# A change to a kernel

A Trainium2 kernel in raw Bass. Each change is traced through the code before it is run; then its result is given, and at the end why.

## The inputs

From the reference program:

~~~python
D_MODEL = 1024
BATCH = 1
SEQ = 512
DEPTH = 2
EPS = 1e-6
MLSTM_HEADS = 4
MLSTM_HEAD_DIM = 128
MLSTM_WIDTH = MLSTM_HEADS * MLSTM_HEAD_DIM
MLSTM_CHUNK = 128
CONV_GROUPS = 4
CONV_CH = D_MODEL // 2
CONV_K = 3
IN0_WIDTH = 4 * MLSTM_WIDTH + 2 * MLSTM_HEADS + 3 * CONV_CH
MIX0_WIDTH = MLSTM_WIDTH + CONV_CH
SB_HEADS = 16
SB_HEAD_DIM = D_MODEL // SB_HEADS
SB_BLOCK = 128
PEER_HEADS = 8
PEER_NKEYS = 128
PEER_EXPERTS = PEER_NKEYS * PEER_NKEYS
PEER_QDIM = 256
PEER_HALF = PEER_QDIM // 2
PEER_TOPK = 16
PEER_TOKEN_BLOCK = 128
kernel_name = "hybrid_mlstm_conv_stickbreak_peer"
_drawn_inputs = setup_inputs
def setup_inputs(seed: int = 0) -> dict:
    key = jax.random.key(seed)
    ks = iter(jax.random.split(key, 40))
    nrm = lambda shape, s: jax.random.normal(next(ks), shape, jnp.float32) * s
    gain = lambda n: 1.0 + 0.02 * jax.random.normal(next(ks), (n,), jnp.float32)
    D = D_MODEL
    inp = {}
    inp["x"] = nrm((BATCH, SEQ, D), 1.0)
    inp["c"] = nrm((BATCH, D), 1.0)
    inp["l0_ada_w"] = nrm((D, 6 * D), 0.2 * D ** -0.5)
    inp["l0_ada_b"] = nrm((6 * D,), 0.01)
    inp["l0_norm_mix"] = gain(D)
    inp["l0_w_in"] = nrm((D, IN0_WIDTH), D ** -0.5)
    inp["l0_b_igate"] = nrm((MLSTM_HEADS,), 0.5)
    inp["l0_b_fgate"] = jnp.linspace(3.0, 6.0, MLSTM_HEADS, dtype=jnp.float32) + nrm((MLSTM_HEADS,), 0.1)
    inp["l0_conv_w"] = nrm((CONV_K, CONV_CH), CONV_K ** -0.5)
    inp["l0_mlstm_norm"] = gain(MLSTM_WIDTH)
    inp["l0_w_out"] = nrm((MIX0_WIDTH, D), MIX0_WIDTH ** -0.5)
    inp["l0_norm_ffn"] = gain(D)
    inp["l0_peer_wq"] = nrm((D, PEER_HEADS * PEER_QDIM), D ** -0.5)
    inp["l0_peer_k1"] = nrm((PEER_NKEYS, PEER_HALF), PEER_HALF ** -0.5)
    inp["l0_peer_k2"] = nrm((PEER_NKEYS, PEER_HALF), PEER_HALF ** -0.5)
    inp["l0_peer_u"] = nrm((PEER_EXPERTS, D), D ** -0.5)
    inp["l0_peer_v"] = nrm((PEER_EXPERTS, D), PEER_HEADS ** -0.5)
    inp["l1_ada_w"] = nrm((D, 6 * D), 0.2 * D ** -0.5)
    inp["l1_ada_b"] = nrm((6 * D,), 0.01)
    inp["l1_norm_mix"] = gain(D)
    inp["l1_w_qkv"] = nrm((D, 3 * D), D ** -0.5)
    inp["l1_q_norm"] = gain(SB_HEAD_DIM)
    inp["l1_k_norm"] = gain(SB_HEAD_DIM)
    inp["l1_w_out"] = nrm((D, D), D ** -0.5)
    inp["l1_norm_ffn"] = gain(D)
    inp["l1_peer_wq"] = nrm((D, PEER_HEADS * PEER_QDIM), D ** -0.5)
    inp["l1_peer_k1"] = nrm((PEER_NKEYS, PEER_HALF), PEER_HALF ** -0.5)
    inp["l1_peer_k2"] = nrm((PEER_NKEYS, PEER_HALF), PEER_HALF ** -0.5)
    inp["l1_peer_u"] = nrm((PEER_EXPERTS, D), D ** -0.5)
    inp["l1_peer_v"] = nrm((PEER_EXPERTS, D), PEER_HEADS ** -0.5)
    return inp
def setup_inputs(seed=0):
    import zlib
    import numpy as np
    out = dict(_drawn_inputs(seed))
    spreads = {}
    factors = {'l0_b_igate': 43.312,
     'l0_mlstm_norm': 2.868,
     'l1_ada_b': 2.75,
     'l1_norm_mix': 3.281,
     'l1_q_norm': 6.577,
     'l1_k_norm': 6.454,
     'l1_norm_ffn': 10.156}
    for name, (base, spread) in spreads.items():
        noise = np.random.default_rng([zlib.crc32(name.encode()), seed]).standard_normal(out[name].shape)
        drawn = base * np.exp(spread * noise) if base else spread * noise
        out[name] = __import__('jax').numpy.asarray(drawn.astype(out[name].dtype))
    for name, factor in factors.items():
        out[name] = (out[name] * factor).astype(out[name].dtype)
    return out
~~~

## The kernel

This version passes the check below. Parts that the changes do not touch are left out, as marked.

~~~python
from contextlib import ExitStack
import concourse.bass as bass
from concourse import mybir
F32 = mybir.dt.float32
F32R = mybir.dt.float32r
BF16 = mybir.dt.bfloat16
U32 = mybir.dt.uint32
ALU = mybir.AluOpType
ACT = mybir.ActivationFunctionType
AX_X = mybir.AxisListType.X
ds = bass.ds
P = 128
SEQ = 512
D = 1024
DC = D // P
EPS = 1e-6
CH = SEQ // P
HEADS = 4
SB_HEADS = 16
HD = D // SB_HEADS
# ... lines 21 to 28 left out
QUAD = 4
FETCHED = P
DENSE_T = SEQ - FETCHED
DENSE_C = DENSE_T // P
PICKS = PH * TOPK
U_ROWS, V_ROWS = 4, 4
# ... lines 35 to 56 left out
def dot_beside(v):
    i, r = divmod(v - 2, V_DOT_EVERY)
    return U_DOTS + i if r == 0 and 0 <= i < PICKS - U_DOTS else None
Z_AT = V_DOT_EVERY * (PICKS - U_DOTS - 1) + 4
assert Z_AT < Z_HALF
# ... lines 62 to 65 left out
MASKED = -1.0e30
HEADS_FROM = 13
ADA_FROM = 6
NO_SIGN = 0x7FFFFFFF
N_IN = 29
N_OUT = DC
# ... lines 72 to 75 left out
OUT0 = IN0 + N_IN
WQ0 = OUT0 + N_OUT
# ... lines 78 to 80 left out
WQ1 = OUT1 + N_OUT
# ... lines 82 to 85 left out
OUTP = (OUT0, OUT1)
RING = 4
LEAD = 3
ADA = 6 * DC
def evacuators():
    dense = "a" * NKEYS + "n" * (NKEYS - DC) + "d" * DC
    layer = "d" * N_OUT + "a" * N_WQ + dense
    return "a" * N_IN + layer + "a" * N_QKV + layer
COUNTS = {"scores": N_WQ, "sc": N_WQ, "ranked": N_WQ, "gate_arg": 1, "gate_exp": 1, "ex": 3, "ex_tp": 3,
          "exT": 5, "hot": QUADS, "one": QUADS, "one_lo": QUADS, "gate_lo": 1, "g_mm": QUADS, "g_hi": QUADS, "g_out": QUADS, "stored0": 16 * PIECES * ((STORED + 1) // 2), "stored1": 16 * PIECES * (STORED // 2), "picked": 2,
          "h_rows": 1, "h_copied": 1, "v_row": 16 * PICKS // V_ROWS, "dotted": PICKS, "z_gel": 2,
          "added": PICKS, "acc": DENSE_C - 1, "y_rows": 2 * DENSE_C, "turned": DC,
          "gel_stored": 16 * (NKEYS // 4 - 1), "unit0": 16 * NKEYS // UNIT - 16, "unit1": 16 * NKEYS // UNIT, "product": NKEYS, "a_hi": NKEYS,
          "acted": NKEYS}
NORMS = ("n0", "f0", "n1", "f1")
NORM_COUNTS = {"sq": DC, "acc": DC, "var": 1, "std": 1, "root": 1, "rstd": 1, "y": DC, "hi": DC, "lo": DC}
BY_VECTOR = {"n0": 0, "f0": DC - 1, "n1": DC // 2, "f1": DC - 1}
SHIFT = {"n0": (0, 0), "f0": (0, 3 * DC), "n1": (1, 0), "f1": (1, 3 * DC)}
def counted(layer):
# ... lines 105 to 116 stand in the diff
def emptied(kind, t):
    return EVAC[:t + 1].count(kind)
def build(nc, stream, x_t, c, ada, ada_b, gains, gate_b, conv_w, mnorm, keys, qk_norm, u0, v0, u1, v1, out_t):
    ctx = ExitStack()
    base = -(-nc.sbuf_base // 64) * 64
    limit = nc.sbuf_usable_end
    place = [base]
    def sb(name, shape, dt=F32):
        size = mybir.dt.size(dt)
        for n in shape[1:]:
            size *= n
        t = nc.alloc_sbuf_tensor_at(name, shape, dt, offset=place[0])
        place[0] += -(-size // 64) * 64
        assert place[0] <= limit, (name, place[0], limit)
        return t
    ident = sb("ident", [P, P])
    identb = sb("identb", [P, P], BF16)
    ones = sb("ones", [P, P])
    mean = sb("mean", [P, 1])
    root_mean = sb("root_mean", [P, CH])
    halfones = sb("halfones", [P, P])
# ... lines 138 to 144 stand in the diff
    gain = sb("gain", [P, 4, DC])
    scol = sb("scol", [P, 4, DC])
    g1p = sb("g1p", [P, 4, DC])
    gateb = sb("gateb", [HEADS, 2])
    convw = sb("convw", [P, HEADS, 3])
    mnormc = sb("mnormc", [P, HEADS])
    qkn = sb("qkn", [P, 2])
    keysT = sb("keysT", [P, 2, 2, NKEYS])
    cvec = sb("cvec", [P, D])
    adacol = sb("adacol", [P, 2])
    grant = sb("grant", [P, 1])
    hot_at = place[0]
    ada_w = sb("ada_w", [P, 2, D])
    raw = sb("raw", [P, RING, D])
    w_hi = sb("w_hi", [P, RING, D], F32R)
    w_lo = sb("w_lo", [P, RING, D], F32R)
    xT = sb("xT", [P, DC, SEQ])
    h_hi_at = place[0]
    h_hi = sb("h_hi", [P, DC, SEQ], F32R)
# ... lines 164 to 169 stand in the diff
    sq = sb("sq", [P, 2, SEQ])
    acc = sb("acc", [P, SEQ])
    hw = sb("hw", [P, DC, SEQ])
    assert place[0] <= limit
    place[0] = arena
    qT = sb("qT", [P, HEADS, SEQ])
    kT = sb("kT", [P, HEADS, SEQ])
    vT = sb("vT", [P, HEADS, SEQ])
    oT = sb("oT", [P, HEADS, SEQ])
    temp_at = place[0]
    cbT = sb("cbT", [P, HEADS, SEQ])
    ccT = sb("ccT", [P, HEADS, SEQ])
    chT = sb("chT", [P, HEADS, SEQ])
    rrow = sb("rrow", [HEADS, CH, P])
    mrow = sb("mrow", [HEADS, CH, P])
    iwrow = sb("iwrow", [HEADS, CH, P])
    emrow = sb("emrow", [HEADS, CH, P])
    wrow = rrow
    v_nat = sb("v_nat", [P, CH, 2 * P])
    k_nat = sb("k_nat", [P, CH - 1, P])
    state = sb("state", [P, CH - 1, 2 * P])
    gcols = sb("gcols", [P, 2, CH, HEADS])
# ... lines 192 to 199 stand in the diff
    li = sb("li", [HEADS, CH, P])
    lf = sb("lf", [HEADS, CH, P])
    t1 = sb("t1", [HEADS, CH, P])
    scanb = sb("scanb", [HEADS, 2, CH, P + P // 2])
    scanm = sb("scanm", [HEADS, 2, CH, P + P // 2])
    assert place[0] <= temp_at + 3 * HEADS * SEQ * 4
    place[0] = arena
    aq = sb("aq", [P, DC, SEQ])
    ak = sb("ak", [P, DC, SEQ])
    av = sb("av", [P, CH, D])
    work_at = place[0]
# ... lines 211 to 215 left out
    assert place[0] <= arena + 64 * KB
    place[0] = work_at
# ... lines 218 to 224 left out
    place[0] = arena
    ada_out = sb("ada_out", [P, ADA_SPARE, D])
    place[0] = arena + 64 * KB
    ada_mid = sb("ada_mid", [P, ADA_SPARE, D])
    place[0] = arena
    sc = sb("sc", [P, N_WQ, CH, NKEYS])
    place[0] = arena
    pick = sb("pick", [P, TOPK, CH * PH, TOPK])
    place[0] = arena + N_WQ * SEQ * 4
# ... lines 234 to 244 left out
    ranked_end = place[0]
    place[0] = arena + N_WQ * SEQ * 4
# ... lines 247 to 249 left out
    place[0] = ranked_end
    assert place[0] <= limit - 4 * SEQ * 4
    place[0] = arena
# ... lines 253 to 258 left out
    place[0] = max(place[0], ranked_end)
# ... lines 260 to 264 left out
    assert place[0] <= limit - 4 * DENSE_T * 4 - (limit % 64)
    place[0] = arena
    y_rows = sb("y_rows", [P, DENSE_C, D])
    place[0] = hot_at
    plane = sb("plane", [P, 2, QUAD, 2, NKEYS], F32R)
    gel_at = limit - 4 * DENSE_T * 4 - (limit % 64)
    place[0] = gel_at
    gel = sb("gel", [P, 4, DENSE_T])
    place[0] = arena
    gates = sb("gates", [P, 2, STORED, UNIT, BATCH])
    gin = sb("gin", [P, 2, UNIT, DENSE_T])
    place[0] = arena + 2 * NKEYS * BATCH * 4
    a_hi = sb("a_hi", [P, A_RING, DENSE_T], F32R)
    a_lo = sb("a_lo", [P, A_RING, DENSE_T], F32R)
    assert place[0] <= ranked_end
    place[0] = h_lo_at
    v_rows = sb("v_rows", [P, V_ROWS, D])
    place[0] = h_hi_at
# ... lines 283 to 289 left out
    misc = [gbank[i // 2][:, 2 * (i % 2):2 * (i % 2) + 2].rearrange("p t n e -> p (t n e)") for i in range(4)]
# ... lines 291 to 297 left out
    def S(name):
        if name not in sems:
            sems[name] = ctx.enter_context(nc.semaphore(name))
        return sems[name]
# ... lines 302 to 316 left out
    def _(sp_):
# ... lines 318 to 350 left out
        for layer in range(2):
# ... lines 352 to 359 left out
            for t in range(DENSE[layer] + FIRST_UNIT_AT + UNIT_LEAD, v0_ + NKEYS):
                u, r = divmod(t - v0_ + 1, UNIT)
# ... lines 362 to 364 left out
            done = v0_ + NKEYS
        sp_.wait_ge(S("out_stored"), 16 * DC)
    @block.gpsimd
    def _(pool):
        def link(ins, n=[0]):
            n[0] += 1
            ins.then_inc(S("pool_link"), 1)
            pool.wait_ge(S("pool_link"), n[0])
        for dst, src in ((adab, ada_b), (gain, gains), (gateb, gate_b), (convw, conv_w), (mnormc, mnorm),
# ... lines 374 to 386 stand in the diff
                               pattern=[[-1, P]], channel_multiplier=1)
        pool.affine_select(out=causal[:], in_=causal[:], compare_op=ALU.is_ge, fill=0.0, base=0,
                           pattern=[[1, P]], channel_multiplier=-1)
        pool.affine_select(out=halfones[:, 0:HD], in_=halfones[:, 0:HD], compare_op=ALU.is_ge, fill=0.0,
                           base=HD - 1, pattern=[[0, HD]], channel_multiplier=-1)
        pool.affine_select(out=halfones[:, HD:], in_=halfones[:, HD:], compare_op=ALU.is_ge, fill=0.0,
                           base=-HD, pattern=[[0, HD]], channel_multiplier=1)
        pool.iota(iota[:], [[1, P]], base=0, channel_multiplier=0,
                  allow_small_or_imprecise_dtypes=True).then_inc(S("const_ready"), 1)
        def low(t, off=0):
            s = t % RING
            pool.wait_ge(split_hi, t + 1 + off)
            pool.tensor_tensor(w_lo[:, s, :], raw[:, s, :], w_hi[:, s, :].bitcast(F32),
                               ALU.subtract).then_inc(split_lo, 1)
        def lows(first, end):
            wait(pool, split_lo, first)
            rounds = (end - first) // RING
            with pool.Fori(0, rounds) as i:
                for t in range(first, first + RING):
                    low(t, i * RING)
            for t in range(first + rounds * RING, end):
                low(t)
# ... lines 409 to 420 left out
        def peer(layer):
# ... lines 422 to 433 left out
            for j in range(PICKS):
                v_fetch(layer, j)
                dotted = dot_beside(j - V_ROWS)
                if dotted is not None and dotted + U_ROWS - 1 < PICKS:
                    u_fetch(layer, dotted + U_ROWS - 1)
        lows(0, DENSE0 + U_EARLY + LOW_AHEAD)
        peer(0)
        lows(DENSE0 + 2 * NKEYS, DENSE1 + U_EARLY + LOW_AHEAD)
        peer(1)
    @block.scalar
    def _(act):
        def high(t, off=0):
            if t >= N_TILES:
                return
            s = t % RING
            act.wait_ge(landed[s], 16 * (t // RING + 1) + off * (16 // RING))
            wait(act, tile_done, t - RING + 1 + off)
            act.activation(w_hi[:, s, :], raw[:, s, :], ACT.Copy).then_inc(split_hi, 1)
        def link(ins, n=[0]):
            n[0] += 1
            ins.then_inc(S("act_link"), 1)
            act.wait_ge(S("act_link"), n[0])
# ... lines 456 to 462 left out
        def ada_load(n):
            b = n % 4
            wait(act, S("ada_used"), n - 3)
            act.dma_start((ada_w, ada_more)[b // 2][:, b % 2, :], ada[2 * DC + n]).then_inc(S(f"ada{b}"), 16)
        def v_ada_load(i):
            act.wait_ge(S("ada_used"), 4 * DC + V_COL + max(i - 1, 0))
            act.dma_start(ada_w[:, i % 2, :], ada[6 * DC + V_COL + i]).then_inc(S(f"ada{i % 2}"), 16)
        def spare_load(tile, col, first, i):
            if i >= ADA_SPARE:
# ... lines 472 to 477 stand in the diff
        act.activation(cvec[:], cvec[:], ACT.Silu).then_inc(S("silu"), 1)
        for k in range(DC):
            square("n0", k, (S("x_landed"), 16))
        def norm(tag):
            l, part = SHIFT[tag]
            act.wait_ge(S("norm_var"), normed(tag, "var") + 1)
            act.activation(root_mean[:], root_mean[:], ACT.Sqrt).then_inc(S("norm_std"), 1)
            for k in range(DC):
                act.wait_ge(S("norm_y"), normed(tag, "y") + k + 1)
                act.activation(h_hi[:, k, :], hw[:, k, :], ACT.Identity, bias=mod[:, l, part + k:part + k + 1]
                               ).then_inc(S("norm_hi"), 1)
        norm("n0")
        ada_load(0)
        ada_load(1)
        def row_log():
            act.wait_ge(S("row_abs"), 1)
            act.preload_act_table_set("natural_log_exp_and_others")
            link(act.activation(t1[:], t1[:], ACT.Exp, scale=-1.0))
            act.activation(t1[:], t1[:], ACT.Ln, bias=1.0).then_inc(S("row_ln"), 1)
        def row_exps():
            act.wait_ge(S("row_m"), 1)
# ... lines 499 to 511 stand in the diff
                               ACT.Copy).then_inc(S("v_nat"), 1)
                act.wait_ge(S("d_arg"), h + 1)
                act.activation(pt[:], pt[:], ACT.Exp, scale=-1.0).then_inc(S("d_exp"), 1)
# ... lines 515 to 520 stand in the diff
                act.wait_ge(S("hm_var"), h + 1)
                act.activation(den_w[:, h, :], den_w[:, h, :], ACT.Sqrt).then_inc(S("hm_std"), 1)
        def conv_high(k):
            act.wait_ge(S("conv"), k + 1)
# ... lines 525 to 531 stand in the diff
                conv_high(0)
            b = bank[t % RING]
            e = emptied_sem["a"]
            which, k = divmod(m - 1, 4)
            if m == 0:
                act.activation(li[:], b[0:HEADS, :].rearrange("p (c n) -> p c n", c=CH), ACT.Copy)
                act.activation(lf[:], b[32:32 + HEADS, :].rearrange("p (c n) -> p c n", c=CH), ACT.Copy
                               ).then_inc(e, 1)
            elif which == 0:
                act.activation(qT[:, k, :], b[:], ACT.Copy, scale=float(P) ** -0.5).then_inc(e, 1)
            elif which == 6:
                act.activation(oT[:, k, :], b[:], ACT.Sigmoid).then_inc(e, 1)
            else:
# ... lines 545 to 550 stand in the diff
                act.wait_ge(S("norm_lo"), normed("n0", "lo") + DC)
            if ADA_FROM - 1 <= m < ADA_FROM + 14:
# ... lines 553 to 565 stand in the diff
        mixed(HEADS - 1)
        def projected_out(layer):
            for m in range(N_OUT):
                t = OUTP[layer] + m
                if m or layer:
                    high(t + LEAD)
                square(f"f{layer}", m, (emptied_sem["d"], emptied("d", t)))
                if m == 0:
                    for i in range(ADA_SPARE):
                        spare_load(ada_out, (0, OUT1_COL)[layer], (0, OUT_DOTS + QKV_DOTS)[layer], i)
# ... lines 576 to 579 left out
        def peer(layer):
            past = counted(layer)
            norm(f"f{layer}")
            def scores_out(m):
                act.wait_ge(S("scores"), past["scores"] + m + 1)
                act.activation(sc[:, m, :, :], misc[m % 2][:].rearrange("p (c n) -> p c n", c=CH),
                               ACT.Copy).then_inc(S("sc"), 1)
            for m in range(N_WQ):
                t = WQ[layer] + m
                high(t + LEAD)
                act.wait_ge(tile_done, t + 1)
                wait(act, S("scores"), past["scores"] + m - 1)
                act.activation(qs[:, m % 2, :], bank[t % RING][:], ACT.Copy
# ... lines 593 to 598 left out
            def u_tile(n, off=0, quads=()):
                t, s = t0 + n, n % 4
                high(t + LEAD, off)
# ... lines 602 to 616 left out
            for n in range(2):
                last = act.activation(h_rows[:, n * SEQ:(n + 1) * SEQ], misc[2 + n][:], ACT.Copy)
# ... lines 619 to 626 left out
            act.activation(ex[:, 2, :, :], ex[:, 2, :, :], ACT.Exp).then_inc(S("gate_exp"), 1)
# ... lines 628 to 630 left out
            for n in range(2):
                act.activation(exT[:, n, :], misc[n][:, 0:DENSE_T], ACT.Copy).then_inc(S("exT"), 1)
            act.activation(gate_hi, misc[2][:, 0:DENSE_T], ACT.Copy).then_inc(S("exT"), 1)
            act.activation(keys_at, iota[:], ACT.Copy).then_inc(S("exT"), 1)
            act.wait_ge(S("exT"), past["exT"] + 3)
            act.activation(high_part, gate_hi.bitcast(F32), ACT.Copy).then_inc(S("exT"), 1)
            def low_planes(q):
# ... lines 638 to 640 left out
                for u in range(QUAD):
                    last = act.activation(plane[:, q % 2, u, 1, :], hot[:, q % 2, 1, u, :].bitcast(F32), ACT.Copy,
                                          scale=gate_lo[:, QUAD * q + u:QUAD * q + u + 1])
                last.then_inc(S("one_lo"), 1)
            def gates_high(q):
# ... lines 646 to 649 left out
                act.activation(stage[:, b % 2, :, o:o + QUAD], gbank[q % 2][:, :, 0].rearrange("p t e -> p e t"),
                               ACT.Copy).then_inc(S("g_hi"), 1)
# ... lines 652 to 656 left out
            def a_high(n, off=0):
                x = gel[:, n % 4, :] if n < KEPT else gin[:, n // UNIT % 2, n % UNIT, :]
                act.wait_ge(S("product"), past["product"] + n + 1 + off)
                act.activation(a_hi[:, n % A_RING, :], x, ACT.Copy).then_inc(S("a_hi"), 1)
# ... lines 661 to 677 left out
            for v in range(NKEYS):
# ... lines 679 to 682 left out
                high(t0 + NKEYS + v + LEAD)
# ... lines 684 to 693 left out
            for c in range(DENSE_C):
                summed(c)
                act.activation(y_rows[:, c, 0:SEQ], sums[c][0][:], ACT.Copy).then_inc(S("y_rows"), 1)
# ... lines 697 to 702 left out
        act.activation(negtri_r[:], negtri[:], ACT.Copy)
        act.activation(negones_r[:], ones[:], ACT.Copy, scale=-1.0).then_inc(S("neg"), 1)
        act.activation(half_r[:], halfones[:], ACT.Copy).then_inc(S("half_r"), 1)
# ... lines 706 to 708 left out
        def v_out(k):
            act.wait_ge(S("av_tp"), k + 1)
            act.activation(av[:, :, k * P:(k + 1) * P], misc[k % 2][:].rearrange("p (c n) -> p c n", c=CH),
                           ACT.Copy).then_inc(S("av_out"), 1)
        for m in range(N_QKV):
            t = QKV1 + m
            high(t + LEAD)
            act.wait_ge(tile_done, t + 1)
            if m < 2 * DC:
# ... lines 718 to 720 left out
                act.activation(qf[:, m % 2, :], bank[t % RING][:], ACT.Copy
                               ).then_inc(emptied_sem["a"], 1)
            else:
# ... lines 724 to 726 left out
                act.activation(qf[:, m % 2, :], bank[t % RING][:], ACT.Copy
# ... lines 728 to 739 left out
        def sticks(h):
            for j in range(CH):
                act.wait_ge(S("z_abs"), CH * h + j + 1)
                zs = sp[:, h % 2, j, j * P:]
                act.activation(zs, zs, ACT.Exp, scale=-1.0).then_inc(S("z_exp"), 1)
                act.wait_ge(S("z_exp"), CH * h + j + 1)
                act.activation(zs, zs, ACT.Ln, bias=1.0).then_inc(S("z_ln"), 1)
        def stick_highs(h):
            wait(act, S("logw"), CH * h)
            for j in range(CH):
                act.wait_ge(S("sp"), CH * h + j + 1)
                act.activation(sp_hi[:, j, j * P:], sp[:, h % 2, j, j * P:], ACT.Copy
                               ).then_inc(S("sp_hi"), 1)
        def weights(h):
            for j in range(CH):
                act.wait_ge(S("logw"), CH * h + together[j])
                wait(act, S("att_out"), h)
                act.activation(att[:, j, j * P:], zq(h, j, j), ACT.Exp).then_inc(S("att"), 1)
        def mixed(h):
            o = HD * (h % 2)
            act.wait_ge(S("att_out"), h + 1)
            act.activation(h_hi[o:o + HD, h // 2, :], obank(h)[o:o + HD, :], ACT.Copy
# ... lines 762 to 779 left out
    def _(pe):
# ... lines 781 to 813 left out
        def v_tile(layer, v):
# ... lines 815 to 822 left out
            for c in range(DENSE_C):
                own = slice(c * P, (c + 1) * P)
                ah, al = a_hi[:, v % A_RING, own], a_lo[:, v % A_RING, own]
                for a, w in ((ah, hi), (al, hi), (ah, lo)):
                    for half in range(2):
                        mm = pe.matmul(sums[c][half][:], a, w[:, half * SEQ:(half + 1) * SEQ],
                                       start=(v == 0 and a is ah and w is hi), stop=(v == NKEYS - 1 and w is lo))
# ... lines 830 to 832 left out
        def turn_sums(layer):
# ... lines 834 to 836 left out
            for k in range(DC):
# ... lines 838 to 840 left out
                for c in range(CH):
                    rows = y_rows[:, c, own] if c < DENSE_C else fetched[:, own]
                    last = pe.transpose(misc[k % 4][:, c * P:(c + 1) * P], rows, ident[:])
                last.then_inc(S("turned"), 1)
        def norm(tag):
# ... lines 846 to 858 left out
            for c in range(CH):
                last = pe.matmul(misc[1][:, c * P:(c + 1) * P], root_mean[:, c:c + 1].to_broadcast([P, P]), ident[:],
                                 start=True, stop=True)
            last.then_inc(S("norm_rstd"), 1)
        def begin(t):
            pe.wait_ge(split_lo, t + 1)
            if t >= RING:
                pe.wait_ge(emptied_sem[EVAC[t - RING]], emptied(EVAC[t - RING], t - RING))
        def highs(t, k, first):
            w = slice(k * P, (k + 1) * P)
            pe.matmul(bank[t % RING][:], w_hi[:, t % RING, w], h_hi[:, k, :], start=first, stop=False)
            pe.matmul(bank[t % RING][:], w_lo[:, t % RING, w], h_hi[:, k, :], start=False, stop=False)
        def lows(t, k, last):
            mm = pe.matmul(bank[t % RING][:], w_hi[:, t % RING, k * P:(k + 1) * P], h_lo[:, k, :], start=False,
                           stop=last)
            if last:
                mm.then_inc(tile_done, 1)
        def first_tiles(tag, t0):
            for t in (t0, t0 + 1):
                begin(t)
                for k in range(DC):
                    if t == t0:
                        pe.wait_ge(S("norm_hi"), normed(tag, "hi") + k + 1)
                    highs(t, k, k == 0)
            for t in (t0, t0 + 1):
                for k in range(DC):
                    if t == t0:
                        pe.wait_ge(S("norm_lo"), normed(tag, "lo") + k + 1)
                    lows(t, k, k == DC - 1)
        def ring_by_rows(t0, ks, by_rows, hi_ready, lo_ready):
            for n, k in enumerate(ks[:by_rows]):
                hi_ready(k)
                for t in range(t0, t0 + RING):
                    if n == 0:
                        begin(t)
                    highs(t, k, n == 0)
                lo_ready(k)
                for t in range(t0, t0 + RING):
                    lows(t, k, False)
            for t in range(t0, t0 + RING):
                for k in ks[by_rows:]:
                    if t == t0:
                        hi_ready(k)
                    highs(t, k, False)
                    if t == t0:
                        lo_ready(k)
                    lows(t, k, k == ks[-1])
        pe.wait_ge(S("const_ready"), 1)
        norm("n0")
        def head_work(h, step):
            if step == 0:
                wait(pe, S("hm_var"), h)
                for k in range(CH - 1):
                    last = pe.transpose(misc[2][:, k * P:(k + 1) * P], kT[:, h, k * P:(k + 1) * P], ident[:])
                last.then_inc(S("k_tp"), 1)
# ... lines 914 to 927 stand in the diff
                for k in range(CH - 1):
                    b = (misc[3], misc[3], misc[0])[k]
                    o = (0, 2 * P, 0)[k]
                    last = pe.matmul(b[:, o:o + 2 * P], k_nat[:, k, :], v_nat[:, k, :], start=True, stop=True)
                last.then_inc(S("state_mm"), 1)
            elif step == 2:
                pe.wait_ge(S("pt"), h + 1)
                pe.wait_ge(S("qw"), h + 1)
                pe.wait_ge(S("state"), h + 1)
                for b, vn, st, done in ((misc[1], lambda k: ones[:], P, "den"),
                                        (misc[2], lambda k: v_nat[:, k, 0:P], 0, "num")):
                    for k in range(CH):
                        c_ = slice(k * P, (k + 1) * P)
                        last = pe.matmul(b[:, c_], vn(k), pt[:, c_], start=True, stop=(k == 0))
                        if k:
# ... lines 943 to 949 stand in the diff
                pe.matmul(misc[3][:], ones[:], qw[:, h, :], start=True, stop=True).then_inc(S("hm_ss"), 1)
        for m in range(N_IN):
            if m == 0:
                ring_by_rows(IN0, [*range(DC)], DC - 2, lambda k: pe.wait_ge(S("norm_hi"), normed("n0", "hi") + k + 1),
                             lambda k: pe.wait_ge(S("norm_lo"), normed("n0", "lo") + k + 1))
            elif m >= RING:
                h_tile(IN0 + m)
            if m == 7:
                pe.wait_ge(S("row_r"), 1)
                for k in range(CH):
                    last = pe.transpose(misc[0][:, k * HEADS:(k + 1) * HEADS], rrow[:, k, :],
                                        ident[0:HEADS, 0:HEADS])
                last.then_inc(S("r_tp"), 1)
# ... lines 963 to 969 stand in the diff
                for k in range(CH):
                    last = pe.transpose(misc[1][:, k * HEADS:(k + 1) * HEADS], wrow[:, k, :],
                                        ident[0:HEADS, 0:HEADS])
# ... lines 973 to 978 stand in the diff
        def mixed_high(k):
            if k < HEADS:
                pe.wait_ge(S("mix_hi"), k + 1)
            else:
                pe.wait_ge(S("conv_hi"), k - HEADS + 1)
        def mixed_low(k):
            if k < HEADS:
# ... lines 986 to 993 stand in the diff
            norm(f"f{layer}")
            def scores(m):
                pe.wait_ge(emptied_sem["a"], emptied("a", WQ[layer] + m))
                wait(pe, S("sc"), past["sc"] + m - 1)
                for k in range(CH):
                    last = pe.matmul(misc[m % 2][:, k * P:(k + 1) * P], qs[:, m % 2, k * P:(k + 1) * P],
                                     keysT[:, layer, m % 2, :], start=True, stop=True)
                last.then_inc(S("scores"), 1)
            for m in range(N_WQ):
# ... lines 1003 to 1010 left out
            def turn_h():
                for k in range(DC):
                    out = gbank[1][:].rearrange("p t n e -> p (t n) e")[:, k, :]
                    for n, h in enumerate((h_hi, h_lo)):
# ... lines 1015 to 1080 left out
        def logits(h):
            o, m = HD * (h % 2), h // 2
            for j in range(CH):
# ... lines 1084 to 1087 left out
                last = pe.matmul(zq(h, j, j)[:, 0:P], identb[:], masked[:], start=False, stop=True,
# ... lines 1089 to 1122 left out
        for m in range(N_OUT):
# ... lines 1124 to 1126 left out
    def _(dve):
        links = [0]
        def link(ins):
            links[0] += 1
            ins.then_inc(S("dve_link"), 1)
            dve.wait_ge(S("dve_link"), links[0])
        def ada_dot(row, dst):
            dve.tensor_tensor_reduce(row, row, cvec[:], 1.0, 0.0, ALU.mult, ALU.add, dst).then_inc(S("ada_used"), 1)
# ... lines 1135 to 1160 left out
        def norm(tag, n):
# ... lines 1162 to 1165 left out
            for k in range(DC):
                dve.wait_ge(S("norm_y"), normed(tag, "y") + k + 1)
                dve.wait_ge(S("norm_hi"), normed(tag, "hi") + k + 1)
                dve.scalar_tensor_tensor(out=h_lo[:, k, :], in0=hw[:, k, :], scalar=mod[:, l, part + k:part + k + 1],
                                         in1=h_hi[:, k, :].bitcast(F32), op0=ALU.add, op1=ALU.subtract
# ... lines 1171 to 1196 left out
        def first_low(k):
            dve.wait_ge(S("norm_hi"), normed("n0", "hi") + k + 1)
            dve.scalar_tensor_tensor(out=h_lo[:, k, :], in0=hw[:, k, :], scalar=mod[:, 0, k:k + 1],
                                     in1=h_hi[:, k, :].bitcast(F32), op0=ALU.add, op1=ALU.subtract
# ... lines 1201 to 1216 left out
        link(dve.memset(small[:], 0.0))
        dve.wait_ge(S("row_ln"), 1)
        link(dve.scalar_tensor_tensor(out=scanb[:, 0, :, H:], in0=lf[:], scalar=0.0, in1=t1[:],
                                      op0=ALU.min, op1=ALU.subtract))
# ... lines 1221 to 1226 left out
        link(dve.tensor_tensor(rrow[:], li[:], bsum, ALU.subtract))
# ... lines 1228 to 1231 left out
        for k in range(CH):
            link(dve.tensor_tensor(small[:, 1, k:k + 1], small[:, 0, k:k + 1], cm[:, k, P - 1:P], ALU.max))
            link(dve.tensor_tensor(small[:, 0, k + 1:k + 2], small[:, 1, k:k + 1], bsum[:, k, P - 1:P], ALU.add))
        for k in range(CH):
            last = dve.tensor_scalar(mrow[:, k, :], cm[:, k, :], small[:, 0, k:k + 1], None, ALU.max)
        link(last)
        dve.tensor_scalar(small[:, 2, 0:CH], small[:, 1, 0:CH], -1.0, None, ALU.mult)
        dve.tensor_tensor(emrow[:], mrow[:], bsum, ALU.add).then_inc(S("row_m"), 1)
# ... lines 1240 to 1244 left out
            first_ada(n)
        dve.wait_ge(S("r_tp"), 1)
        dve.tensor_copy(gcols[:, 0, :, :], misc[0][:, 0:CH * HEADS].rearrange("p (c h) -> p c h", c=CH)
                        ).then_inc(S("cols"), 1)
        for n in range(4, 2 * (11 - ADA_FROM)):
            first_ada(n)
        dve.wait_ge(S("decay_mm"), 1)
        dve.tensor_copy(decay_b[:], misc[2][:, 0:CH * HEADS].rearrange("p (h c) -> p h c", c=CH)
                        ).then_inc(S("cols"), 1)
# ... lines 1254 to 1259 stand in the diff
        def head_work(h, step):
            w0, w1, w2, hm = pt[:], qw[:, h, :], den_w[:, h, :], qT[:, h, :]
            if step == 0:
                dve.wait_ge(S("k_tp"), h + 1)
                for k in range(CH - 1):
                    last = dve.tensor_scalar(k_nat[:, k, :], misc[2][:, k * P:(k + 1) * P],
                                             gcols[:, 1, k, h:h + 1], None, ALU.mult)
                last.then_inc(S("kw"), 1)
                dve.wait_ge(S("m_mm"), h + 1)
                link(dve.tensor_tensor(by_chunk(w0), by_chunk(misc[0][:]),
                                       gcols[:, 0, :, h:h + 1].to_broadcast([P, CH, P]), ALU.subtract))
# ... lines 1271 to 1274 left out
                dve.tensor_tensor(by_chunk(w0), by_chunk(w0), causal[:].unsqueeze(1).to_broadcast([P, CH, P]),
                                  ALU.mult).then_inc(S("pt"), 1)
            elif step == 1:
# ... lines 1278 to 1289 left out
            elif step == 2:
# ... lines 1291 to 1296 left out
            else:
# ... lines 1298 to 1300 left out
                if h == HEADS - 1:
                    for k in range(HEADS):
                        dve.wait_ge(S("conv_hi"), k + 1)
                        dve.tensor_tensor(h_lo[:, HEADS + k, :], chT[:, k, :], h_hi[:, HEADS + k, :].bitcast(F32),
                                          ALU.subtract).then_inc(S("conv_lo"), 1)
# ... lines 1306 to 1310 left out
        def mix(h):
            dve.wait_ge(emptied_sem["a"], N_IN - HEADS + h + 1)
            dve.scalar_tensor_tensor(out=qT[:, h, :], in0=qT[:, h, :], scalar=mnormc[:, h:h + 1],
                                     in1=oT[:, h, :], op0=ALU.mult, op1=ALU.mult).then_inc(S("mix"), 1)
        def mix_low(h):
            dve.wait_ge(S("mix"), h + 1)
            dve.wait_ge(S("mix_hi"), h + 1)
            dve.tensor_tensor(h_lo[:, h, :], qT[:, h, :], h_hi[:, h, :].bitcast(F32), ALU.subtract
# ... lines 1319 to 1329 left out
        for m in range(11, N_IN):
# ... lines 1331 to 1333 left out
            if N_IN - HEADS < m:
                mix(m - N_IN + HEADS - 1)
            if m >= HEADS_FROM:
                head_work(*divmod(m - HEADS_FROM, 4))
# ... lines 1338 to 1348 left out
        def output(layer):
            for m in range(N_OUT):
# ... lines 1351 to 1357 left out
                if layer and 1 <= m < N_OUT - 2:
                    for n in range((0, 0, 2, 4, 7, 10)[m], (0, 2, 4, 7, 10, 12)[m]):
                        spare_dot(ada_out, OUT1_COL + n, OUT_DOTS + QKV_DOTS + n)
                elif layer == 0 and 3 <= m < N_OUT - 2:
# ... lines 1362 to 1364 left out
        def peer(layer):
# ... lines 1366 to 1371 left out
            def step(instructions):
# ... lines 1373 to 1375 left out
            def top16(values, spare, v, i):
                r = range(CH)
                step([lambda c=c: dve.max(v(c)[:, 0:8], values(c)) for c in r])
                step([lambda c=c: dve.max_index(i(c)[:, 0:8], v(c)[:, 0:8], values(c)) for c in r] +
                     [lambda c=c: dve.match_replace(spare(c), v(c)[:, 0:8], values(c), LOWEST) for c in r])
                step([lambda c=c: dve.max(v(c)[:, 8:16], spare(c)) for c in r])
# ... lines 1382 to 1390 left out
            def choose(h):
                at = 0
                for first, end, w in PAIRS:
                    n = end - first
                    last = dve.tensor_tensor(
                        cand[:, :, at:at + n * w].rearrange("p c (a b) -> p c a b", a=n),
                        v16[:, :, h, 0, first:end].unsqueeze(3).to_broadcast([P, CH, n, w]),
                        v16[:, :, h, 1, 0:w].unsqueeze(2).to_broadcast([P, CH, n, w]), ALU.add)
                    at += n * w
                link(last)
                step(top16(lambda c: cand[:, c, :], lambda c: cand2[:, c, :],
# ... lines 1402 to 1406 left out
            dve.tensor_tensor(ex[:, 2, :, :, :], topv[:], topv[:, :, :, 0:1].to_broadcast([P, CH, PH, TOPK]),
                              ALU.subtract).then_inc(S("gate_arg"), 1)
# ... lines 1409 to 1417 left out
            dve.tensor_tensor(i16d[:, :, :, 1:], i16f[:, :, :, 1:], i16f[:, :, :, 0:TOPK - 1], ALU.subtract)
            link(dve.tensor_tensor(pos[:, 1], at_pair, pos[:, 0], ALU.bitwise_and))
            link(dve.tensor_copy(posf[:, 1], pos[:, 1]))
            for half in range(2):
                for k in range(TOPK):
                    last = dve.scalar_tensor_tensor(
                        out=pick[:, k], in0=posf[:, half].rearrange("p (h k) -> p h k", k=TOPK), scalar=float((PAIR_FROM[k], k)[half]),
                        in1=i16d[:, :, half, k:k + 1].to_broadcast(ranks), op0=ALU.is_ge, op1=ALU.mult)
# ... lines 1426 to 1433 left out
            dve.tensor_tensor(ex[:, 2, :, :, :], ex[:, 2, :, :, :],
                              red[:].unsqueeze(3).to_broadcast([P, CH, PH, TOPK]), ALU.mult
# ... lines 1436 to 1444 left out
            dve.tensor_tensor(gate_lo[:], misc[2][:, 0:DENSE_T], gate_hi.bitcast(F32), ALU.subtract
                              ).then_inc(S("gate_lo"), 1)
            dve.wait_ge(S("gate_lo"), past["gate_lo"] + 1)
            def low(t, off=0):
                s = t % RING
                dve.wait_ge(split_hi, t + 1 + off)
                dve.tensor_tensor(w_lo[:, s, :], raw[:, s, :], w_hi[:, s, :].bitcast(F32),
                                  ALU.subtract).then_inc(split_lo, 1)
            def one_hots(q):
# ... lines 1454 to 1457 left out
                dve.tensor_tensor(hot[:, q % 2], keys_at.unsqueeze(1).unsqueeze(1).to_broadcast(full),
                                  exT[:, 0:2, tok].unsqueeze(3).to_broadcast(full),
# ... lines 1460 to 1462 left out
                dve.tensor_tensor(plane[:, q % 2, :, 0, :], hot[:, q % 2, 1].bitcast(F32),
                                  high_part[:, tok].unsqueeze(2).to_broadcast(wide), ALU.mult
# ... lines 1465 to 1473 left out
            def dot(j):
                row = u_rows[:, j % U_ROWS, :]
                dve.wait_ge(S(f"u_row{layer}_{j % U_ROWS}"), 16 * (j // U_ROWS + 1))
                dve.tensor_tensor_reduce(row, row, h_rows[:], 1.0, 0.0, ALU.mult, ALU.add, z[:, j:j + 1]
                                         ).then_inc(S("dotted"), 1)
            def add_row(j):
# ... lines 1480 to 1483 left out
                row = v_rows[:, j % V_ROWS, :]
                dve.wait_ge(S(f"v_row{j % V_ROWS}"), past["v_row"] + 16 * (j // V_ROWS + 1))
                if j == 0:
                    add = dve.tensor_scalar(fetched[:], row, share[:, 0:1], None, ALU.mult)
                else:
                    dve.wait_ge(S("added"), past["added"] + j)
                    add = dve.scalar_tensor_tensor(out=fetched[:], in0=row, scalar=share[:, j:j + 1], in1=fetched[:],
# ... lines 1491 to 1506 left out
            def a_low(n, off=0):
# ... lines 1508 to 1510 left out
                dve.tensor_tensor(lo, x, hi.bitcast(F32), ALU.subtract
# ... lines 1512 to 1528 left out
            for v in range(NKEYS):
# ... lines 1530 to 1533 left out
                if dot_beside(v) is not None:
# ... lines 1535 to 1564 left out
        def square_low(m):
            dve.wait_ge(emptied_sem["a"], emptied("a", QKV1 + m))
            dve.tensor_tensor(qsq_lo[:], qsq[:, m % 2, :], qsq_hi[:, m % 2, :].bitcast(F32),
                              ALU.subtract).then_inc(S("qsq_lo"), 1)
        square_low(0)
        for m in range(2 * DC):
# ... lines 1571 to 1577 left out
            which, k = divmod(m, DC)
# ... lines 1579 to 1599 left out
        def stick_lows(h):
            for j in range(CH):
                dve.wait_ge(S("sp_hi"), CH * h + j + 1)
                dve.tensor_tensor(sp_lo[:, j, j * P:], sp[:, h % 2, j, j * P:], sp_hi[:, j, j * P:].bitcast(F32),
                                  ALU.subtract).then_inc(S("sp_lo"), 1)
        def mixed_low(h):
            o = HD * (h % 2)
            dve.wait_ge(S("o_hi"), h + 1)
            dve.tensor_tensor(h_lo[o:o + HD, h // 2, :], obank(h)[o:o + HD, :],
                              h_hi[o:o + HD, h // 2, :].bitcast(F32), ALU.subtract).then_inc(S("o_lo"), 1)
        sticks(0)
        stick_lows(0)
        for h in range(SB_HEADS):
            if h + 1 < SB_HEADS:
                sticks(h + 1)
            if h:
                mixed_low(h - 1)
            if h + 1 < SB_HEADS:
                stick_lows(h + 1)
        mixed_low(SB_HEADS - 1)
# ... lines 1620 to 1666 left out
~~~

## The check

Each version is built for the chip and then run in the instruction-level simulator with its race detector on. The run must end, and the outputs must be finite and agree with the reference within bounds. A version can fail by a data race, a semaphore race, a deadlock, NaN or inf, wrong values, a read of memory that it has not written, or a refusal by the build. The simulator fills memory that was never written with NaN and refuses most reads of bytes that still belong to an earlier tile.

## Change 1, to the kernel above

~~~diff
--- before.py
+++ after.py
@@ -105,12 +105,14 @@
     return {name: n * layer for name, n in COUNTS.items()}
 def normed(tag, name):
     return NORMS.index(tag) * NORM_COUNTS[name]
+LOW_ROW = 32
 OUT_DOTS, V_DOTS, QKV_DOTS = 6, 18, 12
 V_COL = OUT_DOTS
 QKV_COL = V_COL + V_DOTS
 OUT1_COL = QKV_COL + QKV_DOTS
 N_ADA = 10 * DC
 ADA_SPARE = 4
+OUT_FIRST = 3
 DOTS_AHEAD = 4
 EVAC = evacuators()
 assert len(EVAC) == N_TILES
@@ -138,7 +140,7 @@
     negtri = sb("negtri", [P, P])
     masked = sb("masked", [P, P], BF16)
     causal = sb("causal", [P, P])
-    rowsel = sb("rowsel", [HEADS, HEADS, P])
+    rowsel = sb("rowsel", [LOW_ROW + HEADS, HEADS, P], F32R)
     iota = sb("iota", [P, P])
     mod = sb("mod", [P, 2, ADA])
     adab = sb("adab", [P, 2, ADA])
@@ -164,6 +166,9 @@
     h_lo_at = place[0]
     h_lo = sb("h_lo", [P, DC, SEQ], F32R)
     arena = place[0]
+    place[0] = h_lo_at
+    rowsel_f = sb("rowsel_f", [LOW_ROW + HEADS, HEADS, P])
+    place[0] = arena
     KB = 1024
     ada_first = sb("ada_first", [P, DC, 2, D])
     place[0] = arena + 64 * KB
@@ -192,8 +197,9 @@
     decay_b = sb("decay_b", [P, HEADS, CH])
     small = sb("small", [HEADS, 4, CH + 1])
     pt = sb("pt", [P, SEQ])
-    assert place[0] <= arena + 80 * KB
-    place[0] = arena + 80 * KB
+    rows = sb("rows", [LOW_ROW + HEADS, 3, CH, P], F32R)
+    assert place[0] <= arena + 82 * KB
+    place[0] = arena + 82 * KB
     ada_more = sb("ada_more", [P, 2, D])
     qw, den_w = kT, vT
     place[0] = temp_at
@@ -374,13 +380,16 @@
                          (keysT, keys), (qkn, qk_norm)):
             pool.dma_start(dst[:], src).then_inc(S("small_landed"), 16)
         for t, v in ((ident, 0.0), (identb, 0.0), (ones, 1.0), (mean, 1.0 / D), (halfones, 1.0), (negtri, -1.0),
-                     (masked, MASKED), (causal, 1.0), (rowsel, 0.0)):
-            last = pool.memset(t[:], v)
-        link(last)
+                     (masked, MASKED), (causal, 1.0)):
+            pool.memset(t[:], v)
+        sel = rowsel_f[:]
+        link(pool.memset(sel, 0.0))
         for t in (ident, identb):
             pool.affine_select(out=t[:], in_=t[:], compare_op=ALU.not_equal, fill=1.0, base=0,
                                pattern=[[-1, P]], channel_multiplier=1)
-        pool.affine_select(out=rowsel[:], in_=rowsel[:], compare_op=ALU.not_equal, fill=1.0, base=0,
+        link(pool.affine_select(out=sel, in_=sel, compare_op=ALU.not_equal, fill=1.0, base=0,
+                                pattern=[[-1, HEADS], [0, P]], channel_multiplier=1))
+        pool.affine_select(out=sel, in_=sel, compare_op=ALU.not_equal, fill=1.0, base=-LOW_ROW,
                            pattern=[[-1, HEADS], [0, P]], channel_multiplier=1)
         for t in (negtri, masked):
             pool.affine_select(out=t[:], in_=t[:], compare_op=ALU.is_ge, fill=0.0, base=0,
@@ -472,6 +481,8 @@
                 act.wait_ge(S("ada_used"), 4 * DC + col + i - ADA_SPARE + 1)
             b = (first + i) % ADA_SPARE
             act.dma_start(tile[:, b, :], ada[6 * DC + col + i]).then_inc(S(f"ada_spare{b}"), 16)
+        act.wait_ge(S("const_ready"), 1)
+        act.activation(rowsel[:], rowsel_f[:], ACT.Copy)
         for t in range(RING):
             high(t)
         act.wait_ge(S("c_landed"), 16)
@@ -499,13 +510,16 @@
             for k in range(CH):
                 mp = small[:, 0, k:k + 1]
                 act.activation(iwrow[:, k, :], mrow[:, k, :], ACT.Exp, scale=-1.0, bias=mp)
+                act.activation(rows[0:HEADS, 1, k, :], mrow[:, k, :], ACT.Exp, scale=-1.0, bias=mp)
                 act.activation(small[:, 3, k:k + 1], small[:, 1, k:k + 1], ACT.Exp, scale=-1.0, bias=mp)
+            act.activation(rows[0:HEADS, 0], mrow[:], ACT.Copy)
+            act.activation(rows[0:HEADS, 2], emrow[:], ACT.Exp, scale=-1.0)
             act.activation(emrow[:], emrow[:], ACT.Exp, scale=-1.0).then_inc(S("row_exp"), 1)
             act.wait_ge(S("r_tp"), 1)
             for k in range(CH):
                 last = act.activation(wrow[:, k, :], rrow[:, k, :], ACT.Exp, bias=small[:, 2, k:k + 1])
             last.then_inc(S("row_w"), 1)
-        def head_work(h, step):
+        def head_work(h, step, beside=None):
             if step == 0:
                 act.wait_ge(S("v_tp"), h + 1)
                 act.activation(v_nat[:, :, 0:P], misc[3][:].rearrange("p (c n) -> p c n", c=CH),
@@ -515,6 +529,8 @@
             elif step == 2:
                 act.wait_ge(S("den"), h + 1)
                 act.activation(den_w[:, h, :], misc[1][:], ACT.Abs).then_inc(S("den_abs"), 1)
+                if beside is not None:
+                    high(beside)
                 act.wait_ge(S("hm"), h + 1)
                 act.activation(qw[:, h, :], qT[:, h, :], ACT.Square).then_inc(S("hm_sq"), 1)
             elif step == 3:
@@ -525,7 +541,7 @@
             act.activation(h_hi[:, HEADS + k, :], chT[:, k, :], ACT.Copy).then_inc(S("conv_hi"), 1)
         for m in range(N_IN):
             t = IN0 + m
-            if m:
+            if 0 < m < N_IN - 1:
                 high(t + LEAD)
             act.wait_ge(tile_done, t + 1)
             if m == N_IN - 1:
@@ -545,6 +561,9 @@
                 act.activation((kT, vT, cbT, ccT, chT)[which - 1][:, k, :], b[:], ACT.Copy).then_inc(e, 1)
             if m == 1:
                 row_log()
+            if m == 2:
+                act.activation(rows[:].rearrange("p r c t -> p (r c) t"), ones[0:LOW_ROW + HEADS].unsqueeze(1).to_broadcast(
+                    [LOW_ROW + HEADS, 3 * CH, P]), ACT.Copy, scale=0.0)
             if m == 8:
                 row_exps()
             if m == ADA_FROM - 1:
@@ -553,13 +572,13 @@
                 ada_load(2 * (m - ADA_FROM) + 4)
                 ada_load(2 * (m - ADA_FROM) + 5)
             if HEADS_FROM <= m < N_IN - 1:
-                head_work(*divmod(m - HEADS_FROM, 4))
+                head_work(*divmod(m - HEADS_FROM, 4), beside=t + 1 + LEAD if m == N_IN - 2 else None)
         def mixed(h):
             act.wait_ge(S("mix"), h + 1)
             act.activation(h_hi[:, h, :], qT[:, h, :], ACT.Copy).then_inc(S("mix_hi"), 1)
-        high(OUT0 + LEAD)
         for k in range(1, HEADS):
             conv_high(k)
+        high(OUT0 + LEAD)
         for h in range(HEADS - 1):
             mixed(h)
         head_work(HEADS - 1, 3)
@@ -914,14 +933,14 @@
                 for k in range(CH):
                     last = pe.transpose(misc[3][:, k * P:(k + 1) * P], vT[:, h, k * P:(k + 1) * P], ident[:])
                 last.then_inc(S("v_tp"), 1)
-                pe.matmul(misc[0][:], rowsel[:, h, :], mrow[:], start=True, stop=True).then_inc(S("m_mm"), 1)
+                pe.matmul(misc[0][:], rowsel[:, h, :], rows[:, 0], start=True, stop=True).then_inc(S("m_mm"), 1)
                 for k in range(CH):
                     c_ = slice(k * P, (k + 1) * P)
                     last = pe.matmul(misc[1][:, c_], kT[:, h, c_], qT[:, h, c_], start=True, stop=True)
                 last.then_inc(S("qk_mm"), 1)
             elif step == 1:
                 pe.wait_ge(S("kw"), h + 1)
-                pe.matmul(misc[2][:], rowsel[:, h, :], iwrow[:], start=True, stop=True
+                pe.matmul(misc[2][:], rowsel[:, h, :], rows[:, 1], start=True, stop=True
                           ).then_inc(S("iw_mm"), 1)
                 pe.wait_ge(S("v_nat"), h + 1)
                 pe.wait_ge(S("d_arg"), h + 1)
@@ -943,7 +962,7 @@
                             last = pe.matmul(b[:, c_], state[:, k - 1, st:st + P], qw[:, h, c_],
                                              start=False, stop=True)
                     last.then_inc(S(done), 1)
-                pe.matmul(misc[0][:], rowsel[:, h, :], emrow[:], start=True, stop=True
+                pe.matmul(misc[0][:], rowsel[:, h, :], rows[:, 2], start=True, stop=True
                           ).then_inc(S("em_mm"), 1)
             else:
                 pe.wait_ge(S("hm_sq"), h + 1)
@@ -963,7 +982,8 @@
             if m == 10:
                 pe.wait_ge(S("row_exp"), 1)
                 for h in range(HEADS):
-                    last = pe.matmul(misc[2][:, h * CH:(h + 1) * CH], rowsel[:, h, :], small[:, 3, 0:CH],
+                    last = pe.matmul(misc[2][:, h * CH:(h + 1) * CH], rowsel[0:HEADS, h, :].bitcast(F32),
+                                     small[:, 3, 0:CH],
                                      start=True, stop=True)
                 last.then_inc(S("decay_mm"), 1)
                 pe.wait_ge(S("row_w"), 1)
@@ -973,6 +993,7 @@
                 last.then_inc(S("w_tp"), 1)
             if m == HEADS_FROM:
                 pe.wait_ge(S("cols"), 3)
+                pe.wait_ge(S("row_low"), 1)
                 pe.wait_ge(emptied_sem["a"], emptied("a", IN0 + 12))
             if m >= HEADS_FROM:
                 head_work(*divmod(m - HEADS_FROM, 4))
@@ -986,8 +1007,18 @@
                 pe.wait_ge(S("mix_lo"), k + 1)
             else:
                 pe.wait_ge(S("conv_lo"), k - HEADS + 1)
-        ring_by_rows(OUT0, [*range(HEADS, DC), *range(HEADS)], HEADS, mixed_high, mixed_low)
-        for m in range(RING, N_OUT):
+        def out_tiles():
+            for k in [*range(HEADS, DC), *range(HEADS)]:
+                mixed_high(k)
+                for t in range(OUT0, OUT0 + OUT_FIRST):
+                    if k == HEADS:
+                        begin(t)
+                    highs(t, k, k == HEADS)
+                mixed_low(k)
+                for t in range(OUT0, OUT0 + OUT_FIRST):
+                    lows(t, k, k == HEADS - 1)
+        out_tiles()
+        for m in range(OUT_FIRST, N_OUT):
             h_tile(OUT0 + m)
         def peer(layer):
             past = counted(layer)
@@ -1254,6 +1285,10 @@
         dve.wait_ge(S("w_tp"), 1)
         dve.tensor_copy(gcols[:, 1, :, :], misc[1][:, 0:CH * HEADS].rearrange("p (c h) -> p c h", c=CH)
                         ).then_inc(S("cols"), 1)
+        dve.wait_ge(S("row_exp"), 1)
+        for n, row in enumerate((mrow, iwrow, emrow)):
+            last = dve.tensor_tensor(rows[LOW_ROW:, n], row[:], rows[0:HEADS, n].bitcast(F32), ALU.subtract)
+        last.then_inc(S("row_low"), 1)
         dve.wait_ge(S("cols"), 3)
         def by_chunk(ap):
             return ap.rearrange("p (c n) -> p c n", c=CH)
~~~

### Trace

1. Hunks in order.
 - Constants `LOW_ROW = 32`, `OUT_FIRST = 3`.
 - `rowsel` becomes [36, 4, 128] F32R, still 2048 B per partition. `rowsel_f` is F32, 2048 B, laid over `h_lo`.
 - `rows` [36, 3, 4, 128] F32R follows `pt`. `ada_more` moves from arena+80 KB to arena+82 KB.
 - Pool builds `rowsel_f` with two selects. ACT waits `const_ready` and copies it to `rowsel`.
 - ACT zero-fills `rows` at m == 2, and `row_exps` writes rows 0..3. DVE writes rows 32..35 and increments `row_low`.
 - PE multiplies `rowsel` by `rows` (K=36) for `misc[0]`, `misc[2]`, `misc[0]`. The decay matmul uses a bitcast.
 - ACT issues `high(31)` in head step 2, and `high(32)` after the conv highs.
 - PE starts the out projection with three tiles.

2. Space, in bytes. Before `hot_at`: 1920 (`ident` to `halfones`) + 4608 (`negtri` to `adab`) + 384 + 256 + 2048 + 4096 + 128 = 13440. `ada_w` 8192 and six 16384 buffers give 106496, so the arena is at base+119936.
 Inside it, `qT` to `oT` take 32 KB, three conv buffers 24 KB, four row buffers 8 KB, `v_nat` 4096, `k_nat` 1536, `state` 3072, `gcols` 128, `decay_b` 64, `small` 128, `pt` 2048. That ends at 76608. `rows` adds 6144, giving 82752 against 83968, so that assert holds.
 `ada_more` ends at arena+92160, which is base+212096. The Trainium skill gives about 208 KiB usable, 212992, leaving 896 B for the base. `nc.sbuf_base` is not printed, so a small base fits; this stays a minor risk.

3. Can `rows` (arena+76608 to 82752) collide with `hw`, which spans arena+70 KB to 86 KB? The fill at m == 2 comes after ACT's `act.wait_ge(tile_done, t + 1)`, value 3. PE's tile 0 waits on `norm_lo` for every k before its last low, so `first_low` has read all of `hw`. ACT's own `hw` reads raise `norm_hi`, which `first_low` waits on. The overlap is ordered.
 The f0 norm's `hw` comes after the head work, because the out tiles need `mix_lo` from head 3. `ada_mid` (64 to 80 KB) already covers `pt`, which is read in the same PE step as `rows[:, 2]`; its load lines are left out.

4. `ada_more` at 82 to 90 KB: entries 2 and 3 load at m = 5 or later, after the printed `norm_lo` wait. `gel` near the limit belongs to the peer phase. No new overlap in time.

5. `rowsel_f` values. The memset is linked, so all earlier memsets finish too. Select one writes 1 where p-h = 0, and `link` waits for it. Select two writes 1 where p-32-h = 0. For h=0 these are p=0 and 32, for h=3 p=3 and 35; p=4..31 stay 0.
 Does `const_ready` cover the second select? Each Q7 core works in order, and iota completes only when all cores have done their shares. ACT then waits `const_ready` ≥ 1. Pool needs nothing from ACT before that point, so no cycle appears.

6. Could `h_lo` be written before the copy reads it? `first_low` waits `norm_hi`, which ACT increments after the copy. PE's first `rowsel` read, at m == 10, waits `row_exp`, a later ACT increment. Both are ordered.

7. Are `rows` fully written? The fill source `ones[0:36]` broadcast to [36, 12, 128] matches `rows` rearranged. With scale 0 it gives finite 0, and ACT already waited `const_ready`. At m == 8 ACT overwrites partitions 0..3. By then `tile_done` ≥ 8 required tile 7, whose bank waited on ACT's emptying of tile 3, so the fill is finished.

8. `row_exps`: k=0 writes `rows[0:4,1,0]`, k=3 writes `rows[0:4,1,3]`. Plane 0 copies `mrow`. Plane 2 takes the exp of `emrow` before the in-place exp, which comes last and increments `row_exp`. The source is therefore still the argument, and both exps see the same input.

9. DVE lows wait `row_exp` ≥ 1, then subtract the high from `mrow`, `iwrow` and the already exponentiated `emrow`. `wrow = rrow` is another buffer than `mrow`. Both inputs start in quadrant 0, so the two-input quadrant hang does not apply, and the output at partition 32 is a legal quadrant start. Shapes are [4, 4, 128] throughout. The third increments `row_low`, and DVE's FIFO covers the other two.

10. PE waits `row_low` at m == 13, before head 0. DVE's waits before it are `w_tp` (PE, m == 10) and `row_exp` (ACT, m == 8). Neither depends on PE's m == 13.

11. Matmul legality and value. `rowsel[:, h, :]` is [36, 128] and `rows[:, 0]` is [36, 512], both F32R from partition 0, with output one bank of 512 fp32. The sum is 1·high + 1·low, with zeros elsewhere. The low part restores most of what rounding drops. `iwrow` ≤ 1, and `mrow` of tens leaves a small error. Infinity minus infinity would need `emrow` past about 88 in the exponent; with an input bias near 20 that looks unlikely, and 0·inf would already have poisoned the old matmul. The decay matmul uses `rowsel[0:4]` as F32, holding exact 0 and 1, against F32 `small`, a matched dtype pair.

12. Highs. m=1 calls `high(4)`, m=27 calls `high(30)`, and m=28 now skips. At m=27, divmod(14, 4) = (3, 2), so `beside` = 27+1+3 = 31. `high(31)` needs `tile_done` ≥ 28, already waited by ACT. Slot 3's last reader was tile 27. `high(32)` follows the conv highs and needs `tile_done` ≥ 29, which ACT met at m=28. In projected_out, m=1 calls `high(33)`. The sequence 30, 31, 32, 33 has no gap or repeat.

13. Could `high(31)` stall ACT between `den_abs` and the `hm` wait? It needs the landed DMA and finished PE work only. The printed pool lows for earlier tiles need only `split_hi`. No dependence on `hm_sq` shows.

14. `out_tiles`: k=4 begins tiles 29, 30, 31 with start true. These need the emptying of 25, 26, 27 and `split_lo` up to 32, which `high(31)` supplies. Middle k=7 accumulates. Then k=0..3 follow, and k=3 closes each with `last` true, incrementing `tile_done` to 30, 31, 32. `h_tile(32)` to `h_tile(36)` follow, eight tiles in all. Each tile has its own bank, so no start clears another group. Tile 32 needs `high(32)`, which precedes ACT's waits on `mix`.

15. A cycle at head 3, step 3? ACT does conv highs, `high(32)`, mixed 0..2, then the Sqrt. DVE increments `mix` for 0..2 at m=26, 27, 28 before that head step, and its `conv_lo` waits only on conv highs that ACT has already issued. Closed on the printed lines.

16. Weighing. No fault is found. The riskiest new access is the fill of `rows` over `hw`, closed by the `tile_done` wait that implies all `norm_lo`. What remains is the 896 B space margin and hidden reuse lines. The forecast is a pass.

Verdict before the run: it passes the check (chance of passing: 80 in 100).

### Result

The version passed the check. It also gave the right result on a Trainium2 chip.

## Why change 1 passed

A near version failed with a data race:

~~~text
RaceCondition: Single-core race (core 0)
READ(rowsel_f_80) without proper synchronization with prior op WRITE(rowsel_f_80) which is Pool instruction #24, but this READ is only synchronized with Pool instructions through #20.
Prior Instruction I-1033 :  PL TensorScalarAffineSelect out=[dt.float32@rowsel_f_80_set:[[512, 36], [1, 512]]] in=[R[Pool_val_1065353216_1034], dt.float32@rowsel_f_80_set:[[512, 36], [1, 512]]] base=0 pattern=[[-1, 4], [0, 128]] channel_multiplier=1 compare_op=AluOpType.not_equal fill_value=nan 
[cut]
~~~

From that version to this one:

~~~diff
--- before.py
+++ after.py
@@ -388,6 +388,6 @@
             pool.affine_select(out=t[:], in_=t[:], compare_op=ALU.not_equal, fill=1.0, base=0,
                                pattern=[[-1, P]], channel_multiplier=1)
-        pool.affine_select(out=sel, in_=sel, compare_op=ALU.not_equal, fill=1.0, base=0,
-                           pattern=[[-1, HEADS], [0, P]], channel_multiplier=1)
+        link(pool.affine_select(out=sel, in_=sel, compare_op=ALU.not_equal, fill=1.0, base=0,
+                                pattern=[[-1, HEADS], [0, P]], channel_multiplier=1))
         pool.affine_select(out=sel, in_=sel, compare_op=ALU.not_equal, fill=1.0, base=-LOW_ROW,
                            pattern=[[-1, HEADS], [0, P]], channel_multiplier=1)
~~~

The place most easily broken is the building of `rowsel_f` on Pool. The memset, the select with `base=0` and the select with `base=-LOW_ROW` all touch the same 36 partitions, and each select reads what the previous instruction wrote. `link(pool.memset(sel, 0.0))` orders the first pair. The added `link(pool.affine_select(out=sel, ... base=0,` orders the second: it increments `pool_link` on completion and makes Pool wait for it.

The near version has no `link` on that select. Its message names the prior write, a `TensorScalarAffineSelect` on `rowsel_f_80` with `base=0`, as Pool #24, while the read is synchronized only through #20. The reader is cut off; it is likely the `base=-LOW_ROW` select that follows.

The deciding rule comes from the message: program order on Pool does not order this read after the write. The GPSIMD page states the hazard for partitions that a different core wrote. Here both selects start at the same partition, so each core rereads its own share. The near version's effect on a chip is not run and stays unclear.

The later copy `act.activation(rowsel[:], rowsel_f[:], ACT.Copy)` follows `act.wait_ge(S("const_ready"), 1)`, which the later iota raises.

The trace in hindsight. The forecast was right. Step 5 decided it, closing the select pair with "`link` waits for it", though step 16 ranked the fill of `rows` as riskier.

Step 14 is false in "Each tile has its own bank": `bank[t % RING]` puts tiles 29, 30, 31 in banks 1, 2, 3, but tile 33 reuses bank 1. The three tiles open together are separate.

Step 10 is false in "DVE's waits before it are `w_tp` (PE, m == 10) and `row_exp`": `row_ln`, `r_tp` (m == 7) and `decay_mm` (m == 10) also precede it; none needs m == 13.

The 896 B margin recounts, and the pass settles that it fits. The reuse of `ada_mid` rested on left-out load lines; overflow in `emrow` rested on a guess. Neither broke this run.

To carry over. When an in-place Pool select is added that reads what an earlier one wrote, check that the earlier one's completion is covered by a wait or an explicit drain before the next reads it; the checker does not accept Pool program order for that pair.
